# A change to a kernel

A Trainium2 kernel in Tile for eight cores. Each change is traced through the code before it is run; then its result is given, and at the end why.

## The inputs

From the reference program:

~~~python
D_MODEL = 4096
BATCH = 1
SEQ = 256
DEPTH = 1
HEAD_DIM = 128
N_HEADS = D_MODEL // HEAD_DIM
N_HEADS_A = N_HEADS // 2
N_HEADS_B = N_HEADS - N_HEADS_A
D_A = N_HEADS_A * HEAD_DIM
D_B = N_HEADS_B * HEAD_DIM
D_MIX = D_A + D_B
DILATED_PATTERNS = ((128, 1), (512, 4), (2048, 16))
Q_BLOCK = 128
NSA_KV_HEADS = 2
NSA_GROUP = N_HEADS_B // NSA_KV_HEADS
D_KV_B = NSA_KV_HEADS * HEAD_DIM
CMP_BLOCK = 32
CMP_STRIDE = 16
CMP_HIDDEN = 2 * HEAD_DIM
SLC_BLOCK = 64
SLC_TOP = 16
SLC_LOCAL = 2
WIN_B = 512
NORM_EPS = 1e-6
kernel_name = 'hybrid_dilated_nsa_block'
_drawn_inputs = setup_float32
def setup_float32(seed: int = 0) -> dict:
    key = jax.random.key(0)
    ks = jax.random.split(key, 14)
    d_in = sum(_in_widths())
    f = CMP_BLOCK * HEAD_DIM
    nrm = jax.random.normal
    return {
        'x': nrm(ks[0], (BATCH, SEQ, D_MODEL), jnp.float32),
        'norm_g': 1.0 + 0.02 * nrm(ks[1], (DEPTH, D_MODEL), jnp.float32),
        'w_in': nrm(ks[2], (DEPTH, D_MODEL, d_in), jnp.float32) * D_MODEL ** -0.5,
        'cmp_k_pe': 0.1 * nrm(ks[3], (DEPTH, CMP_BLOCK, HEAD_DIM), jnp.float32),
        'cmp_k_w1': nrm(ks[4], (DEPTH, f, CMP_HIDDEN), jnp.float32) * f ** -0.5,
        'cmp_k_w2': nrm(ks[5], (DEPTH, CMP_HIDDEN, HEAD_DIM), jnp.float32) * CMP_HIDDEN ** -0.5,
        'cmp_v_pe': 0.1 * nrm(ks[6], (DEPTH, CMP_BLOCK, HEAD_DIM), jnp.float32),
        'cmp_v_w1': nrm(ks[7], (DEPTH, f, CMP_HIDDEN), jnp.float32) * f ** -0.5,
        'cmp_v_w2': nrm(ks[8], (DEPTH, CMP_HIDDEN, HEAD_DIM), jnp.float32) * CMP_HIDDEN ** -0.5,
        'out_g_a': 1.0 + 0.02 * nrm(ks[9], (DEPTH, D_A), jnp.float32),
        'out_g_b': 1.0 + 0.02 * nrm(ks[10], (DEPTH, D_B), jnp.float32),
        'w_out': nrm(ks[11], (DEPTH, D_MIX, D_MODEL), jnp.float32) * D_MIX ** -0.5,
        'final_g': 1.0 + 0.02 * nrm(ks[12], (D_MODEL,), jnp.float32),
    }
def setup_float32(seed=0):
    import zlib
    import numpy as np
    out = dict(_drawn_inputs(seed))
    spreads = {}
    factors = {'norm_g': 3.205,
     'cmp_k_pe': 8.0,
     'out_g_a': 30.867,
     'out_g_b': 32.096,
     'final_g': 8.297,
     'cmp_v_pe': 5.465}
    for name, (base, spread) in spreads.items():
        noise = np.random.default_rng([zlib.crc32(name.encode()), seed]).standard_normal(out[name].shape)
        drawn = base * np.exp(spread * noise) if base else spread * noise
        out[name] = jnp.asarray(drawn.astype(out[name].dtype))
    for name, factor in factors.items():
        out[name] = (out[name] * factor).astype(out[name].dtype)
    return out
def setup_inputs():
    return {k: jnp.asarray(v).astype(jnp.bfloat16) for k, v in setup_float32(0).items()}
~~~

## The kernel

This version passes the check below.

~~~python
import math
import numpy as np
import concourse.bass as bass
from concourse import mybir
from concourse.libnrt import PhysicalAddress, get_dma_mask_from_physical, logical_to_physical_core_id
F32 = mybir.dt.float32
BF16 = mybir.dt.bfloat16
ALU = mybir.AluOpType
ACT = mybir.ActivationFunctionType
AX = mybir.AxisListType
ET = mybir.EngineType
NEG = -1.0e30
EPS = 1e-6
QA, KA, VA, ZA, QB, KV, ZB, GB = 0, 2048, 4096, 6144, 8192, 10240, 11776, 13824
CORES = ("core_a", "core_b", "hbm")
def input_shard_spec():
    return {
        "x": (None, None, CORES),
        "norm_g": (None, CORES),
        "cmp_k_pe": (None, CORES, None),
        "cmp_k_w1": (None, CORES, None),
        "cmp_v_pe": (None, CORES, None),
        "cmp_v_w1": (None, CORES, None),
        "out_g_a": (None, CORES),
        "out_g_b": (None, CORES),
        "w_out": (None, None, CORES),
        "final_g": (CORES,),
    }
def _slopes():
    sl = (2.0 ** (-8.0 * np.arange(1, 17) / 16)).astype(np.float32).reshape(8, 1, 2)
    return np.ascontiguousarray(np.broadcast_to(sl, (8, 128, 2)))
def kernel(tc, ins, outs):
    nc = tc.nc
    x, w_in, w_out, out = ins["x"], ins["w_in"], ins["w_out"], outs[0]
    sl_np = _slopes()
    sl_d = nc.inline_tensor(sl_np, name="slope_const")
    pe_, dve, act, pool, sp = nc.tensor, nc.vector, nc.scalar, nc.gpsimd, nc.sync
    groups = [list(range(8))]
    with (
        tc.sbuf_pool(name="sb", bufs=1) as sb,
        tc.sbuf_pool(name="wp", bufs=33) as wp,
        tc.sbuf_pool(name="tmp", bufs=3) as tp,
        tc.psum_pool(name="ps", bufs=8) as pp,
        tc.manual_schedule(),
    ):
        def bank(dt=F32):
            t = pp.tile([128, 512 if dt == F32 else 1024], dt, name="bank", tag="bank")
            return t
        xn = sb.tile([128, 2, 512], BF16, name="xn")
        ng = sb.tile([128, 4], BF16, name="ng")
        x_s = [sb.tile([128, 130 if p == 3 else 128], F32, name=f"x_s{p}") for p in range(4)]
        x_all = [sb.tile([128, 8, 130 if p == 3 else 128], F32, name=f"x_all{p}") for p in range(4)]
        idf = sb.tile([128, 128], F32, name="idf")
        idb = sb.tile([128, 128], BF16, name="idb")
        onesb = sb.tile([128, 128], BF16, name="onesb")
        rows = sb.tile([12, 128], BF16, name="rows")
        cols = sb.tile([128, 12], F32, name="cols")
        mA = sb.tile([128, 384], F32, name="mA")
        mC = sb.tile([128, 2, 15], F32, name="mC")
        cend = sb.tile([128, 2, 15], F32, name="cend")
        rvis = sb.tile([128, 2], F32, name="rvis")
        slp = sb.tile([128, 2], F32, name="slp")
        jrow = sb.tile([128, 384], F32, name="jrow")
        mB = sb.tile([128, 384], F32, name="mB")
        biasA = sb.tile([128, 2, 384], F32, name="biasA")
        biasB = sb.tile([128, 2, 384], F32, name="biasB")
        biasC = sb.tile([128, 2, 30], F32, name="biasC")
        warm = sb.tile([128, 512], BF16, name="warm")
        rr = sb.tile([128, 2], F32, name="rr")
        mhalf = sb.tile([128, 2], F32, name="mhalf")
        R = sb.tile([128, 256], F32, name="R")
        gates = sb.tile([128, 2, 6], F32, name="gates")
        w1 = sb.tile([128, 2, 4, 256], BF16, name="w1")
        w2 = sb.tile([128, 2, 2, 128], BF16, name="w2")
        gfin = sb.tile([128, 512], BF16, name="gfin")
        kv_s = sb.tile([128, 2, 192], BF16, name="kv_s")
        kv_all = sb.tile([128, 2, 1536], BF16, name="kv_all")
        kvg = sb.tile([128, 2, 4, 128], BF16, name="kvg")
        kwT = sb.tile([128, 2, 256], BF16, name="kwT")
        cT = sb.tile([128, 2, 2, 272], BF16, name="cT")
        rl = sb.tile([128, 2, 4, 30], BF16, name="rl")
        h_s = sb.tile([128, 120], F32, name="h_s")
        h_all = sb.tile([128, 8, 120], F32, name="h_all")
        kcmpT = sb.tile([128, 15], BF16, name="kcmpT")
        vcmp = sb.tile([128, 128], BF16, name="vcmp")
        qbT = sb.tile([128, 2, 256], BF16, name="qbT")
        qaT = sb.tile([128, 2, 256], BF16, name="qaT")
        kaT = sb.tile([128, 2, 256], BF16, name="kaT")
        va = sb.tile([128, 2, 256], BF16, name="va")
        I32 = mybir.dt.int32
        cntA, dist, dmod = biasA[:, 1, :], biasA[:, 0, :].bitcast(I32), biasB[:].bitcast(I32)
        oT = sb.tile([128, 4, 256], F32, name="oT")
        hitA = oT[:].rearrange("p a c -> p (a c)")[:, 0:384]
        y_s = [sb.tile([128, 130], F32, name=f"y_s{i}") for i in range(4)]
        y_all = [sb.tile([128, 8, 130], F32, name=f"y_all{i}") for i in range(4)]
        rab = sb.tile([128, 2, 2], F32, name="rab")
        tmpo = sb.tile([128, 2, 512], F32, name="tmpo")
        u_s = [sb.tile([128, 258], F32, name=f"u_s{i}") for i in range(2)]
        u_all = [sb.tile([128, 8, 258], F32, name=f"u_all{i}") for i in range(2)]
        shared = [t[:] for t in x_all] + [kv_all[:], h_all[:]] + [t[:] for t in y_all] + [t[:] for t in u_all]
        with tc.collective(replica_groups=groups, shared_outs=shared, sems=14) as cc:
            dve.memset(warm[:], 0.0)
            pool.memset(idf[:], 1.0)
            pool.affine_select(out=idf[:], in_=idf[:], pattern=[[-1, 128]], compare_op=ALU.is_equal,
                               fill=0.0, base=0, channel_multiplier=1)
            pool.tensor_copy(idb[:], idf[:])
            def after(inst, first, reason):
                tc.add_manual_dep(
                    inst.ins, first.ins.name,
                    mybir.DependencyInfo(mybir.DependencyClass.Sync, mybir.DependencyReason.DATA),
                    reason=reason)
            last = []
            DEPTH = 4
            def dma(out_ap, in_ap, paced=True):
                d = sp.dma_start(out=out_ap, in_=in_ap)
                if paced:
                    if len(last) >= DEPTH:
                        after(d, last[-DEPTH], "pace")
                    last.append(d)
                return d
            def kslice(t, i):
                return t.rearrange("(r q p) c -> q p r c", q=4, p=128)[i // 2, :, 4 * (i % 2):4 * (i % 2) + 4, :]
            def wtile():
                return wp.tile([128, 4, 262], BF16, name="wc", tag="wc")
            def wload(c0, i):
                t = wtile()
                dma(t[:, :, 0:256], kslice(w_in[0, :, bass.ds(c0, 256)], i))
                return t
            gcol = ins["norm_g"][0, :].rearrange("(k p) -> p k", p=128)
            act.dma_start(out=ng[:, 0:1], in_=gcol[:, 0:1])
            apid = act.partition_id()
            sp.dma_start(out=xn[:, :, 0:128], in_=x[0, :, 0:128].rearrange("(t p) c -> p t c", p=128))
            sp.dma_start(out=xn[:, :, 128:512], in_=x[0, :, 128:512].rearrange("(t p) c -> p t c", p=128))
            pid = sp.partition_id()
            vpid = dve.partition_id()
            others = {ET.SP: sp.snap((pid + 7) >> 3)}
            vhalf = nc.s_assert_within(vpid >> 2, 0, 1, skip_runtime_bounds_check_because="core index is below 8")
            p256 = sp.snap(pid * 256)
            p192 = sp.snap(pid * 192 + KV)
            wA = [[wtile()], [], [], []]
            last.append(act.dma_start(out=wA[0][0][:, :, 0:256],
                                      in_=kslice(w_in[0, :, bass.ds(act.snap(apid * 192 + KV), 256)], 0)))
            act.dma_start(out=rows[0:2, :], in_=ins["out_g_a"][0, :].rearrange("(k p) -> k p", p=128))
            act.dma_start(out=rows[2:4, :], in_=ins["out_g_b"][0, :].rearrange("(k p) -> k p", p=128))
            act.dma_start(out=rows[4:8, :], in_=ins["cmp_k_pe"][0, :, :])
            act.dma_start(out=rows[8:12, :], in_=ins["cmp_v_pe"][0, :, :])
            qb0 = wtile()
            qsrc = kslice(w_in[0, :, bass.ds(p256 + QB, 256)], 0)
            dma(qb0[:, 0:2, 0:256], qsrc[:, 0:2, :], False)
            sp.dma_start(out=ng[:, 1:4], in_=gcol[:, 1:4])
            wbank = bank()
            def warmup(n):
                for _ in range(n):
                    pe_.matmul(wbank[:], warm[:, 0:128], warm[:], start=True, stop=True)
            warmup(4)
            def xpiece(p):
                tx = bank(BF16)
                for tt in range(2):
                    pe_.transpose(tx[:, tt * 128:(tt + 1) * 128], xn[:, tt, p * 128:(p + 1) * 128], idb[:])
                return dve.tensor_tensor(out=x_s[p][:, 0:128].bitcast(BF16), in0=tx[:, 0:256],
                                         in1=ng[:, p:p + 1].to_broadcast([128, 256]), op=ALU.mult)
            ev0 = xpiece(0)
            warmup(1)
            for p in range(1, 4):
                xpiece(p)
            warmup(3)
            for tt in range(2):
                junk = tp.tile([128, 512], BF16, name="junk", tag="junk")
                act.activation(out=junk[:], in_=xn[:, tt, :], func=ACT.Square,
                               accum_out=x_s[3][:, 128 + tt:129 + tt])
            tpc = bank(BF16)
            def bcast(i, dst, src, pat, dep=None):
                inc = cc.remote_dma_broadcast_einops(dst, src, remote_sem=cc.sems[i], repeat=pat)
                if dep is not None:
                    after(cc.last_trigger, dep, "order on the DMA engines")
                cc.wait_inc(cc.sems[i], inc, acquire=[dst])
            for i in range(8):
                for a, c0 in enumerate((p192, p256 + QB, p256 + KA, p256 + QA)):
                    if i or a > 0:
                        if i == 0 and a == 1:
                            dma(qb0[:, 2:4, 0:256], qsrc[:, 2:4, :])
                            after(last[-1], ev0, "after the first piece")
                            wA[a].append(qb0)
                        else:
                            wA[a].append(wload(c0, i))
                        if i == 4 and a == 1:
                            dma(slp[:], sl_d[bass.ds(pid, 1), :, :].rearrange("o p c -> p (o c)"), False)
            def consts_0():
                pool.memset(onesb[:], 1.0)
                pool.memset(mhalf[:], -0.5)
                pool.iota(jrow[:, 0:128], pattern=[[1, 128]], base=0, channel_multiplier=0,
                          allow_small_or_imprecise_dtypes=True)
                pool.iota(jrow[:, 128:384], pattern=[[1, 256]], base=0, channel_multiplier=0,
                          allow_small_or_imprecise_dtypes=True)
                pool.memset(mB[:], 0.0)
                pool.affine_select(out=mB[:, 0:128], in_=mB[:, 0:128], pattern=[[-1, 128]],
                                   compare_op=ALU.is_ge, fill=NEG, base=0, channel_multiplier=1)
                pool.affine_select(out=mB[:, 128:384], in_=mB[:, 128:384], pattern=[[-1, 256]],
                                   compare_op=ALU.is_ge, fill=NEG, base=128, channel_multiplier=1)
                pool.iota(dist[:, 0:128], pattern=[[-1, 128]], base=1024, channel_multiplier=1)
                pool.iota(dist[:, 128:384], pattern=[[-1, 256]], base=1024 + 128, channel_multiplier=1)
                pool.iota(cend[:], pattern=[[0, 2], [16, 15]], base=31, channel_multiplier=0,
                          allow_small_or_imprecise_dtypes=True)
                pool.memset(mC[:], 0.0)
                pool.affine_select(out=mC[:], in_=mC[:], pattern=[[128, 2], [-16, 15]], compare_op=ALU.is_ge, fill=NEG,
                                   base=-31, channel_multiplier=1)
                pool.memset(rvis[:], 1.0)
                pool.affine_select(out=rvis[:], in_=rvis[:], pattern=[[128, 2]], compare_op=ALU.is_ge, fill=0.0,
                                   base=-31, channel_multiplier=1)
            def xcast(p):
                bcast(p, x_all[p][:], x_s[p][:], "R p c -> S p R c", last_x[(0, 3, 11, 18)[p]] if p else None)
            last_x = list(last)
            xcast(0)
            consts_0()
            seqs = {"va": [], "zb": [], "za": []}
            g0 = sp.snap(pid * 6 + GB)
            for i in range(8):
                seqs["va"].append(wload(p256 + VA, i))
                dma(seqs["va"][i][:, :, 256:262], kslice(w_in[0, :, bass.ds(g0, 6)], i), False)
            dma(w2[:, 0], ins["cmp_k_w2"][0].rearrange("(i p) c -> p i c", p=128))
            dma(w1[:, 0], ins["cmp_k_w1"][0].rearrange("(i p) c -> p i c", p=128))
            dma(w1[:, 1], ins["cmp_v_w1"][0].rearrange("(i p) c -> p i c", p=128))
            for nm, off in (("za", ZA), ("zb", ZB)):
                for i in range(8):
                    seqs[nm].append(wload(p256 + off, i))
                    if nm == "za" and i == 3:
                        dma(w2[:, 1], ins["cmp_v_w2"][0].rearrange("(i p) c -> p i c", p=128))
            wo = []
            korder = [(br, h, r) for br in range(2) for h in range(2) for r in range(8)]
            for n in range(16):
                br, h, r = korder[2 * n]
                t = wtile()
                src = w_out[0, br * 2048:(br + 1) * 2048, :].rearrange("(r h p) c -> h p r c", h=2, p=128)
                dma(t[:].rearrange("p a b -> p (a b)")[:, 0:1024].rearrange("p (a b) -> p a b", a=2),
                    src[h, :, r:r + 2, :])
                wo.append(t)
                if n == 3:
                    dma(gfin[:], ins["final_g"][:].partition_broadcast(128))
            def xk(kt, lo=0, n=256):
                return x_all[kt // 8][:, kt % 8, lo // 2:(lo + n) // 2].bitcast(BF16)
            kvp, qbp, kap, qap = ([bank(), bank()] for _ in range(4))
            def rms_scale(dst, src, n):
                dve.tensor_scalar(out=dst, in0=src, scalar1=1.0 / n, scalar2=EPS, op0=ALU.mult, op1=ALU.add)
                pool.tensor_tensor(out=dst, in0=dst, in1=mhalf[:, 0:dst.shape[1]], op=ALU.pow)
            diag = sb.tile([128, 2, 2, 128], BF16, name="diag")
            rhl = sb.tile([128, 2, 2], F32, name="rhl")
            rhb = sb.tile([128, 2], BF16, name="rhb")
            SC = 128.0 ** -0.5
            for i in range(8):
                for j in range(4):
                    for tt in range(2):
                        pe_.matmul(kvp[tt][:, 0:192], xk(4 * i + j, tt * 128, 128), wA[0][i][:, j, 0:192],
                                   start=(4 * i + j == 0), stop=(4 * i + j == 31))
                if i == 0:
                    pe_.transpose(tpc[:, 0:12], rows[:], idb[0:12, 0:12])
                    dve.tensor_copy(cols[:], tpc[:, 0:12])
                    dve.tensor_scalar(out=cols[:, 0:4], in0=cols[:, 0:4], scalar1=0.5, scalar2=None, op0=ALU.mult)
                if i == 1:
                    dve.tensor_scalar(out=cntA, in0=dist, scalar1=1024.0 + 128.0, scalar2=None, op0=ALU.is_le)
                    for n, m in enumerate((3, 15)):
                        dve.tensor_scalar(out=dmod[:, n, :], in0=dist, scalar1=m, scalar2=None, op0=ALU.bitwise_and)
                        dve.tensor_scalar(out=hitA, in0=dmod[:, n, :], scalar1=0.0, scalar2=None, op0=ALU.is_equal)
                        dve.tensor_tensor(out=cntA, in0=cntA, in1=hitA, op=ALU.add)
                    dve.tensor_scalar(out=mA[:], in0=cntA, scalar1=0.5, scalar2=NEG, op0=ALU.is_lt, op1=ALU.mult)
                    dve.tensor_tensor(out=mA[:], in0=mA[:], in1=mB[:], op=ALU.add)
                    for edge, step in ((1.5, math.log(2.0)), (2.5, math.log(1.5))):
                        dve.tensor_scalar(out=hitA, in0=cntA, scalar1=edge, scalar2=step, op0=ALU.is_gt, op1=ALU.mult)
                        dve.tensor_tensor(out=mA[:], in0=mA[:], in1=hitA, op=ALU.add)
                for a, dst in ((1, qbp), (2, kap), (3, qap)):
                    if i == 7 and a == 3:
                        rp = bank()
                        for tt in range(2):
                            for p in range(2):
                                pe_.matmul(rp[:, tt * 128:(tt + 1) * 128], onesb[:], diag[:, p, tt, :],
                                           start=(p == 0), stop=(p == 1))
                    for j in range(4):
                        for h in range(2):
                            pe_.matmul(dst[h][:, 0:256], wA[a][i][:, j, h * 128:(h + 1) * 128], xk(4 * i + j),
                                       start=(4 * i + j == 0), stop=(4 * i + j == 31))
                    if i == 0 and a == 2:
                        for p in range(1, 4):
                            xcast(p)
                            if p == 1:
                                for t in u_all:
                                    pool.memset(t[:], 0.0)
                    if i == 6 and a == 1:
                        dve.tensor_reduce(out=rr[:], in_=x_all[3][:, :, 128:130].rearrange("p r t -> p t r"),
                                          axis=AX.X, op=ALU.add)
                        rms_scale(rr[:], rr[:], 4096.0)
                        dve.tensor_copy(rhb[:], rr[:])
                        dve.tensor_copy(rhl[:, 0, :], rhb[:])
                        dve.tensor_tensor(out=rhl[:, 1, :], in0=rr[:], in1=rhl[:, 0, :], op=ALU.subtract)
                        for p in range(2):
                            for tt in range(2):
                                dve.tensor_scalar(out=diag[:, p, tt, :], in0=idb[:], scalar1=rhl[:, p, tt:tt + 1],
                                                  scalar2=None, op0=ALU.mult)
                        for h in range(2):
                            dve.scalar_tensor_tensor(out=biasB[:, h, :], in0=jrow[:], scalar=slp[:, h:h + 1], in1=mB[:],
                                                     op0=ALU.mult, op1=ALU.add)
                            dve.scalar_tensor_tensor(out=biasA[:, h, :], in0=jrow[:], scalar=slp[:, h:h + 1], in1=mA[:],
                                                     op0=ALU.mult, op1=ALU.add)
                            dve.scalar_tensor_tensor(out=biasC[:, h, :], in0=cend[:].rearrange("p t c -> p (t c)"), scalar=slp[:, h:h + 1],
                                                 in1=mC[:].rearrange("p t c -> p (t c)"), op0=ALU.mult, op1=ALU.add)
                    if i == 7 and a == 1:
                        for tt in range(2):
                            act.activation(out=kv_s[:, tt, :], in_=kvp[tt][:, 0:192], func=ACT.Copy,
                                           scale=rr[:, tt:tt + 1])
                        bcast(4, kv_all[:].rearrange("p a (r c) -> p a r c", r=8), kv_s[:], "R p a c -> S p a R c")
            dve.tensor_copy(R[:], rp[:, 0:256])
            for h in range(2):
                for dst, src, sc in ((qaT, qap, SC), (kaT, kap, 1.0)):
                    dve.scalar_tensor_tensor(out=dst[:, h, :], in0=src[h][:, 0:256], scalar=sc, in1=R[:],
                                             op0=ALU.mult, op1=ALU.mult)
            for h in range(2):
                dve.scalar_tensor_tensor(out=qbT[:, h, :], in0=qbp[h][:, 0:256], scalar=SC, in1=R[:],
                                         op0=ALU.mult, op1=ALU.mult)
            def wst(nm, h, half, box):
                if half == 0:
                    box[h] = bank()
                for kt in range(16 * half, 16 * half + 16):
                    pe_.matmul(box[h][:, 0:256], seqs[nm][kt // 4][:, kt % 4, h * 128:(h + 1) * 128],
                               xk(kt), start=(kt == 0), stop=(kt == 31))
            def nat_k(nm, j, box):
                for tt in range(2) if j == 0 else ():
                    box[tt] = bank()
                for kt in range(8 * j, 8 * j + 8):
                    for tt in range(2):
                        pe_.matmul(box[tt][:, 0:262], xk(kt, tt * 128, 128), seqs[nm][kt // 4][:, kt % 4, :],
                                   start=(kt == 0), stop=(kt == 31))
            def wst_k(nm, j, box):
                for h in range(2) if j == 0 else ():
                    box[h] = bank()
                for kt in range(8 * j, 8 * j + 8):
                    for h in range(2):
                        pe_.matmul(box[h][:, 0:256], seqs[nm][kt // 4][:, kt % 4, h * 128:(h + 1) * 128],
                                   xk(kt), start=(kt == 0), stop=(kt == 31))
            def s_stage(qT, kT):
                ps = bank()
                pe_.matmul(ps[:, 0:128], qT[:, 0:128], kT[:, 0:128], start=True, stop=True)
                pe_.matmul(ps[:, 128:384], qT[:, 128:256], kT, start=True, stop=True)
                return ps
            def m_stage(ps, bias):
                m = tp.tile([128, 8], F32, name="mm", tag="mm", bufs=7)
                e = tp.tile([128, 384], BF16, name="ee", tag="ee", bufs=6)
                for i, (lo, hi) in enumerate(((0, 128), (128, 384))):
                    t = tp.tile([128, 256], F32, name="sc", tag="sc", bufs=4)
                    dve.tensor_tensor_reduce(out=t[:, 0:hi - lo], in0=ps[:, lo:hi], in1=bias[:, lo:hi], scale=-1.0,
                                             scalar=3.0e38, op0=ALU.add, op1=ALU.min, accum_out=m[:, i:i + 1])
                    act.activation(out=e[:, lo:hi], in_=t[:, 0:hi - lo], func=ACT.Exp, bias=m[:, i:i + 1], scale=-1.0,
                                   accum_out=m[:, 2 + i:3 + i])
                return e, m
            def g_stage(em, gate):
                e, m = em
                p = tp.tile([128, 384], BF16, name="pt", tag="pt", bufs=6)
                dve.reciprocal(out=m[:, 4:6], in_=m[:, 2:4])
                for i, (lo, hi) in enumerate(((0, 128), (128, 384))):
                    if gate is None:
                        dve.tensor_scalar(out=p[:, lo:hi], in0=e[:, lo:hi], scalar1=m[:, 4 + i:5 + i], scalar2=None,
                                          op0=ALU.mult)
                    else:
                        dve.tensor_scalar(out=p[:, lo:hi], in0=e[:, lo:hi], scalar1=m[:, 4 + i:5 + i], scalar2=gate(i),
                                          op0=ALU.mult, op1=ALU.mult)
                return p
            def t_stage(p):
                t = bank(BF16)
                for i in range(3):
                    dst = (0, 1, 2)[i]
                    pe_.transpose(t[:, dst * 128:(dst + 1) * 128], p[:, i * 128:(i + 1) * 128], idb[:])
                pT = tp.tile([128, 384], BF16, name="pT", tag="pT", bufs=6)
                act.activation(out=pT[:], in_=t[:, 0:384], func=ACT.Copy)
                return pT
            def pv_stage(po, pT, v0, v1, first, lastp):
                pe_.matmul(po[:, 0:256], v0, pT[:, 0:256], start=first, stop=False, skip_group_check=True)
                pe_.matmul(po[:, 128:256], v1, pT[:, 256:384], start=False, stop=lastp, skip_group_check=True)
            vab, zab, zbb = {}, {}, {}
            gr = sb.tile([128, 2, 6], F32, name="gr")
            def evac_v(tt):
                act.activation(out=va[:, tt, :], in_=vab[tt][:, 0:256], func=ACT.Copy, scale=rr[:, tt:tt + 1])
                dve.tensor_scalar(out=gr[:, tt, :], in0=vab[tt][:, 256:262], scalar1=rr[:, tt:tt + 1],
                                  scalar2=None, op0=ALU.mult)
            def finish_o(idx, po):
                dve.tensor_copy(oT[:, idx, :], po[:, 0:256])
                sq = tp.tile([128, 256], BF16, name="sq", tag="sq", bufs=2)
                act.activation(out=sq[:], in_=po[:, 0:256], func=ACT.Square)
                return sq
            def ss_stage(idx, sq):
                s = bank()
                for tt in range(2):
                    pe_.matmul(s[:, tt:tt + 1], sq[:, tt * 128:(tt + 1) * 128], onesb[:, 0:1], start=True, stop=True)
                dve.tensor_copy(y_s[idx][:, 128:130], s[:, 0:2])
            def z_fin(idx, box, h):
                gcol = cols[:, idx:idx + 1]
                zs = tp.tile([128, 256], F32, name="zs", tag="zs", bufs=2)
                dve.tensor_tensor(out=zs[:], in0=box[h][:, 0:256], in1=R[:], op=ALU.mult)
                th = tp.tile([128, 256], F32, name="th", tag="th", bufs=2)
                act.activation(out=th[:], in_=zs[:], func=ACT.Tanh, scale=0.5)
                dve.scalar_tensor_tensor(out=th[:], in0=th[:], scalar=1.0, in1=zs[:], op0=ALU.add, op1=ALU.mult)
                dve.scalar_tensor_tensor(out=y_s[idx][:, 0:128].bitcast(BF16), in0=oT[:, idx, :], scalar=gcol, in1=th[:],
                                         op0=ALU.mult, op1=ALU.mult)
                bcast(6 + idx, y_all[idx][:], y_s[idx][:], "R p c -> S p R c")
            def pv_b(psT, pwT, pcT):
                po = bank()
                pv_stage(po, psT, kvg[:, 0, 1, :], kvg[:, 1, 1, :], True, False)
                pv_stage(po, pwT, kvg[:, 0, 3, :], kvg[:, 1, 3, :], False, False)
                pe_.matmul(po[:, 0:256], vcmp[0:15, :], pcT[0:15, :], start=False, stop=True, skip_group_check=True)
                return po
            def c_stage():
                ps = bank()
                for h in range(2):
                    for tt in range(2):
                        pe_.matmul(ps[:, (2 * h + tt) * 15:(2 * h + tt) * 15 + 15], qbT[:, h, tt * 128:(tt + 1) * 128],
                                   kcmpT[:], start=True, stop=True)
                t = sb.tile([128, 4, 15], F32, name="tc")
                mc = sb.tile([128, 3, 4], F32, name="mc")
                ec = sb.tile([128, 4, 15], F32, name="ec")
                pc = sb.tile([128, 4, 15], BF16, name="pc")
                dve.tensor_tensor(out=t[:].rearrange("p a c -> p (a c)"), in0=ps[:, 0:60],
                                  in1=biasC[:].rearrange("p h c -> p (h c)"), op=ALU.add)
                dve.tensor_reduce(out=mc[:, 0, :], in_=t[:], axis=AX.X, op=ALU.max)
                dve.tensor_tensor(out=t[:], in0=t[:], in1=mc[:, 0, :].unsqueeze(2).to_broadcast([128, 4, 15]),
                                  op=ALU.subtract)
                act.activation(out=ec[:], in_=t[:], func=ACT.Exp)
                dve.tensor_reduce(out=mc[:, 1, :], in_=ec[:], axis=AX.X, op=ALU.add)
                dve.reciprocal(out=mc[:, 2, :], in_=mc[:, 1, :])
                dve.tensor_tensor(out=mc[:, 2, :].rearrange("p (h t) -> p h t", h=2),
                                  in0=mc[:, 2, :].rearrange("p (h t) -> p h t", h=2),
                                  in1=gates[:].rearrange("p t (h b) -> p h t b", h=2)[:, :, :, 0], op=ALU.mult)
                dve.tensor_tensor(out=pc[:], in0=ec[:], in1=mc[:, 2, :].unsqueeze(2).to_broadcast([128, 4, 15]),
                                  op=ALU.mult)
                return pc
            def ct_stage(pc):
                t = bank(BF16)
                for i in range(4):
                    pe_.transpose(t[0:15, i * 128:(i + 1) * 128], pc[:, i, :], idb[:])
                pcT = sb.tile([128, 512], BF16, name="pcT")
                act.activation(out=pcT[0:15, :], in_=t[0:15, 0:512], func=ACT.Copy)
                return pcT
            gate = lambda h, b: (lambda tt: gates[:, tt, h * 3 + b:h * 3 + b + 1])
            nat_k("va", 0, vab)
            tk = bank(BF16)
            tkv = tk[:].rearrange("p (a t) -> p a t", a=4)
            for kvi in range(2):
                for g in range(2):
                    for tt in range(2):
                        c0 = kvi * 256 + g * 128
                        pe_.transpose(tkv[:, kvi * 2 + g, tt * 128:(tt + 1) * 128], kv_all[:, tt, c0:c0 + 128], idb[:])
            dve.tensor_copy(cT[:, 0, :, 0:256], tkv[:, 0:2, :])
            act.activation(out=cT[:, 1, :, 0:256], in_=tkv[:, 2:4, :], func=ACT.Copy)
            vgrp = dve.snap(vhalf * 128)
            kvv = kv_all[:].rearrange("p t (i c) -> p t i c", c=256)
            for tt in range(2):
                dve.tensor_copy(kvg[:, tt], kvv[:, tt, 2:6, bass.ds(vgrp, 128)])
            vl = dve.snap(vpid * 4)
            for kvi in range(2):
                dve.tensor_tensor(out=rl[:, kvi].rearrange("p i (g c) -> p g i c", g=2),
                                  in0=cT[:, kvi, :, bass.ds(vl, 240)].rearrange("p g (c s) -> p g s c", s=16)[:, :, 0:4, :],
                                  in1=cols[:, 4 + kvi * 4:8 + kvi * 4].unsqueeze(1).unsqueeze(3).to_broadcast([128, 2, 4, 15]),
                                  op=ALU.add)
            sa0 = s_stage(qaT[:, 0, :], kaT[:, 0, :])
            ea0 = m_stage(sa0, biasA[:, 0])
            nat_k("va", 1, vab)
            sa1 = s_stage(qaT[:, 1, :], kaT[:, 1, :])
            ea1 = m_stage(sa1, biasA[:, 1])
            pa0 = g_stage(ea0, None)
            tk2 = bank(BF16)
            for a, c in ((0, 0), (1, 2)):
                for tt in range(2):
                    pe_.transpose(tk2[:, a * 256 + tt * 128:a * 256 + (tt + 1) * 128], kvg[:, tt, c, :], idb[:])
            act.activation(out=kwT[:].rearrange("p a t -> p (a t)"), in_=tk2[:, 0:512], func=ACT.Copy)
            nat_k("va", 2, vab)
            ss0 = s_stage(qbT[:, 0, :], kwT[:, 0, :])
            es0 = m_stage(ss0, biasB[:, 0])
            pa1 = g_stage(ea1, None)
            pa0T = t_stage(pa0)
            nat_k("va", 3, vab)
            hp = bank()
            for kvi in range(2):
                for half in range(2):
                    o0 = (kvi * 2 + half) * 30
                    for i in range(4):
                        pe_.matmul(hp[:, o0:o0 + 30], w1[:, kvi, i, half * 128:(half + 1) * 128], rl[:, kvi, i, :],
                                   start=(i == 0), stop=(i == 3))
            dve.tensor_copy(h_s[:], hp[:, 0:120])
            bcast(5, h_all[:], h_s[:], "R p c -> S p R c")
            evac_v(0)
            evac_v(1)
            act.activation(out=gates[:], in_=gr[:], func=ACT.Tanh, scale=0.5)
            sw0 = s_stage(qbT[:, 0, :], kwT[:, 1, :])
            ew0 = m_stage(sw0, biasB[:, 0])
            dve.tensor_scalar(out=gates[:], in0=gates[:], scalar1=0.5, scalar2=0.5, op0=ALU.mult, op1=ALU.add)
            g0v = gates[:].rearrange("p t (h b) -> p t h b", h=2)[:, :, :, 0]
            dve.tensor_tensor(out=g0v, in0=g0v, in1=rvis[:].unsqueeze(2).to_broadcast([128, 2, 2]), op=ALU.mult)
            pa1T = t_stage(pa1)
            ps0 = g_stage(es0, gate(0, 1))
            wst_k("za", 0, zab)
            po = bank()
            pv_stage(po, pa0T, va[:, 0, 0:128], va[:, 1, 0:128], True, True)
            sqa0 = finish_o(0, po)
            ss1 = s_stage(qbT[:, 1, :], kwT[:, 0, :])
            es1 = m_stage(ss1, biasB[:, 1])
            pw0 = g_stage(ew0, gate(0, 2))
            ps0T = t_stage(ps0)
            wst_k("za", 1, zab)
            po = bank()
            pv_stage(po, pa1T, va[:, 0, 128:256], va[:, 1, 128:256], True, True)
            sqa1 = finish_o(1, po)
            hh = sb.tile([128, 4, 15], F32, name="hh")
            vg15 = dve.snap(vhalf * 15)
            dve.tensor_reduce(out=hh[:], in_=h_all[:].rearrange("p r (a c) -> p a c r", a=4)[:, :, bass.ds(vg15, 15), :],
                              axis=AX.X, op=ALU.add)
            h2 = sb.tile([128, 4, 15], F32, name="h2")
            hg = sb.tile([128, 4, 15], BF16, name="hg")
            dve.tensor_tensor(out=h2[:], in0=hh[:], in1=hh[:], op=ALU.mult)
            dve.tensor_scalar(out=h2[:], in0=h2[:], scalar1=0.044715, scalar2=1.0, op0=ALU.mult, op1=ALU.add)
            dve.tensor_tensor(out=h2[:], in0=h2[:], in1=hh[:], op=ALU.mult)
            act.activation(out=h2[:], in_=h2[:], func=ACT.Tanh, scale=0.7978845608028654)
            dve.scalar_tensor_tensor(out=hg[:], in0=h2[:], scalar=1.0, in1=hh[:], op0=ALU.add, op1=ALU.mult)
            sw1 = s_stage(qbT[:, 1, :], kwT[:, 1, :])
            ew1 = m_stage(sw1, biasB[:, 1])
            ps1 = g_stage(es1, gate(1, 1))
            ss_stage(0, sqa0)
            pw0T = t_stage(pw0)
            wst_k("za", 2, zab)
            pw1 = g_stage(ew1, gate(1, 2))
            cp = bank()
            for half in range(2):
                pe_.matmul(cp[:, 0:15], w2[:, 0, half, :], hg[:, half, :], start=(half == 0), stop=(half == 1))
            for half in range(2):
                pe_.matmul(cp[0:15, 128:256], hg[:, 2 + half, :], w2[:, 1, half, :], start=(half == 0), stop=(half == 1))
            dve.tensor_scalar(out=kcmpT[:], in0=cp[:, 0:15], scalar1=0.5, scalar2=None, op0=ALU.mult)
            dve.tensor_scalar(out=vcmp[0:15, :], in0=cp[0:15, 128:256], scalar1=0.5, scalar2=None, op0=ALU.mult)
            ss_stage(1, sqa1)
            wst_k("za", 3, zab)
            ps1T = t_stage(ps1)
            pc = c_stage()
            pw1T = t_stage(pw1)
            z_fin(0, zab, 0)
            z_fin(1, zab, 1)
            wst("zb", 0, 0, zbb)
            pcT = ct_stage(pc)
            wst("zb", 0, 1, zbb)
            sqb0 = finish_o(2, pv_b(ps0T, pw0T, pcT[:, 0:256]))
            sqb1 = finish_o(3, pv_b(ps1T, pw1T, pcT[:, 256:512]))
            wst("zb", 1, 0, zbb)
            ss_stage(2, sqb0)
            z_fin(2, zbb, 0)
            ss_stage(3, sqb1)
            wst("zb", 1, 1, zbb)
            z_fin(3, zbb, 1)
            def branch_scale(br):
                s4 = tp.tile([128, 2, 2], F32, name="s4", tag="s4", bufs=2)
                for h in range(2):
                    v = y_all[br * 2 + h][:, :, 128:130]
                    dve.tensor_reduce(out=s4[:, h, :], in_=v.rearrange("p r t -> p t r"), axis=AX.X, op=ALU.add)
                dve.tensor_tensor(out=rab[:, br, :], in0=s4[:, 0, :], in1=s4[:, 1, :], op=ALU.add)
                rms_scale(rab[:, br, :], rab[:, br, :], 2048.0)
            def oproj(br, outs_, hs=(0, 1)):
                for h in hs:
                    for r in range(8):
                        n = (br * 2 + h) * 8 + r
                        wt = wo[n // 2][:].rearrange("p a b -> p (a b)")[:, (n % 2) * 512:(n % 2) * 512 + 512]
                        for tt, dst, lo, hi in outs_:
                            pe_.matmul(dst[:, 0:hi - lo], y_all[br * 2 + h][:, r, tt * 64:(tt + 1) * 64].bitcast(BF16),
                                       wt[:, lo:hi], start=(h == 0 and r == 0), stop=(h == 1 and r == 7))
            cuts = ((0, 0, 256), (0, 256, 512), (1, 0, 320), (1, 320, 512))
            def span(i):
                tt, lo, hi = cuts[i]
                return tt, lo, hi, (slice(0, 1 + hi // 2) if lo == 0 else slice(1 + lo // 2, 258)), (0 if lo == 0 else 257)
            def to_rank0(items):
                for arm in tc.SwitchCoreId([ET.Pool]):
                    rank = arm.logical % 8
                    root = PhysicalAddress.from_phys(
                        logical_to_physical_core_id(arm.logical - rank, arm.node_id_4), node_id=arm.node_id_4)
                    for i in items:
                        tt, lo, hi, sl, c = span(i)
                        cc.remote_dma(u_all[tt][:, rank, sl], u_s[tt][:, sl], remote_sem=cc.sems[10 + i], pid=root.pnc,
                                      routing_id=root.rid,
                                      dma_engine_mask=get_dma_mask_from_physical(arm.pa.phys, root.phys))
                    if rank == 0:
                        for i in items:
                            tt, lo, hi, sl, c = span(i)
                            inc = 0
                            for k in range(8):
                                peer = logical_to_physical_core_id(arm.logical + k, arm.node_id_4)
                                inc += bin(get_dma_mask_from_physical(peer, root.phys)).count("1")
                            cc.wait_inc(cc.sems[10 + i], inc, acquire=[u_all[tt][:, :, sl]])
            us = {}
            def mix(i):
                tt, lo, hi, sl, c = span(i)
                n = hi - lo
                u = us[i] = tp.tile([128, 512], F32, name="u", tag="u", bufs=2)
                dve.scalar_tensor_tensor(out=u[:, 0:n], in0=accb[i][:, 0:n], scalar=rab[:, 1, tt:tt + 1],
                                         in1=tmpo[:, tt, lo:hi], op0=ALU.mult, op1=ALU.add)
            def square(i):
                tt, lo, hi, sl, c = span(i)
                n = hi - lo
                junk = tp.tile([128, 512], BF16, name="junk", tag="junk")
                act.activation(out=junk[:, 0:n], in_=us[i][:, 0:n], func=ACT.Square, accum_out=u_s[tt][:, c:c + 1])
            def gain(i):
                tt, lo, hi, sl, c = span(i)
                dve.tensor_tensor(out=u_s[tt][:, 1 + lo // 2:1 + hi // 2].bitcast(BF16), in0=us[i][:, 0:hi - lo],
                                  in1=gfin[:, lo:hi], op=ALU.mult)
            def tail1(i):
                mix(i)
                square(i)
                gain(i)
            epst = sb.tile([128, 1], F32, name="epst")
            rt = sb.tile([128, 2, 4], F32, name="rt")
            def ss_sum(dst, tt, c):
                dve.tensor_reduce(out=dst, in_=u_all[tt][:, :, c:c + 1].rearrange("p r t -> p t r"), axis=AX.X, op=ALU.add)
            def pre(tt):
                ss_sum(rt[:, tt, 0:1], tt, 0)
                dve.tensor_scalar(out=rt[:, tt, 0:1], in0=rt[:, tt, 0:1], scalar1=1.0 / 4096.0, scalar2=EPS,
                                  op0=ALU.mult, op1=ALU.add)
            def root(tt):
                ss_sum(rt[:, tt, 1:2], tt, 257)
                act.activation(out=rt[:, tt, 2:3], in_=rt[:, tt, 1:2], func=ACT.Sqrt, scale=1.0 / 4096.0,
                               bias=rt[:, tt, 0:1])
            def recip(tt):
                dve.reciprocal(out=rt[:, tt, 3:4], in_=rt[:, tt, 2:3])
            def put(tt, r0, n=2, on_act=False):
                v = u_all[tt][:, r0:r0 + n, 1:257].bitcast(BF16)
                if on_act:
                    act.activation(out=v, in_=v, func=ACT.Copy, scale=rt[:, tt, 3:4])
                else:
                    dve.tensor_scalar(out=v, in0=v, scalar1=rt[:, tt, 3:4], scalar2=None, op0=ALU.mult)
                stores.append((out[0, tt * 128:(tt + 1) * 128, :].rearrange("p (r c) -> p r c", r=8)[:, r0:r0 + n, :], v))
            stores = []
            acca = [bank(), bank()]
            accb = [bank() for _ in range(4)]
            def part(i, hs=(0, 1)):
                tt, lo, hi = cuts[i]
                oproj(1, ((tt, accb[i], lo, hi),), hs)
            def plus_x(tt):
                dve.scalar_tensor_tensor(out=tmpo[:, tt, :], in0=acca[tt][:], scalar=rab[:, 0, tt:tt + 1],
                                         in1=xn[:, tt, :], op0=ALU.mult, op1=ALU.add)
            oproj(0, ((0, acca[0], 0, 512), (1, acca[1], 0, 512)))
            branch_scale(0)
            plus_x(0)
            dve.memset(epst[:], EPS)
            act.activation(out=rt[:, 0, 0:1], in_=epst[:], func=ACT.Sqrt)
            branch_scale(1)
            plus_x(1)
            part(0, (0,))
            part(1, (0,))
            part(0, (1,))
            tail1(0)
            part(1, (1,))
            tail1(1)
            to_rank0((0, 1))
            pre(0)
            part(2)
            mix(2)
            root(0)
            square(2)
            gain(2)
            recip(0)
            put(0, 0, 1)
            put(0, 1, 1, on_act=True)
            part(3)
            tail1(3)
            to_rank0((2, 3))
            put(0, 2)
            put(0, 4, on_act=True)
            put(0, 6)
            pre(1)
            root(1)
            recip(1)
            put(1, 0, 1)
            put(1, 1, 2)
            put(1, 6, on_act=True)
            put(1, 3, 3)
            for arm in tc.Switch(others, 2):
                if arm == 0:
                    for dst, src in stores:
                        sp.dma_start(out=dst, in_=src)
~~~

## The check

Each version is built for the chip and then run in the instruction-level simulator with its race detector on. The run must end, and the outputs must be finite and agree with the reference within bounds. A version can fail by a data race, a semaphore race, a deadlock, NaN or inf, wrong values, a read of memory that it has not written, or a refusal by the build. The simulator fills memory that was never written with NaN and refuses most reads of bytes that still belong to an earlier tile. Tile gives a tile its slot at its first write; tiles of one tag take their slots in the order in which the code first writes them, while other ready work may be reordered; a deadlock over slots is found when the kernel is built. The race detector takes semaphore waits and drains, with what follows from them, as order. Queue order serves between TensorE's matmuls and transposes, except in the row-tile case below; on another engine it does not order a compute instruction's write after an earlier compute instruction's read, whatever the distance. It also counts as data races, when nothing orders them, two engines on one PSUM bank and 32-partition quadrant, reads included; two matmuls from different row tiles of one tiling mode into one bank and quadrant; and two Pool instructions in which different Q7 cores both read or both write the same 16 partitions, the cores being counted from each operand's start partition. A wait on an engine's compute instruction covers its earlier compute instructions. Most reads of SBUF or PSUM bytes last written under another tensor's name are refused, padding included.

## Change 1, to the kernel above

~~~diff
--- before.py
+++ after.py
@@ -126,10 +126,9 @@
                 t = wtile()
                 dma(t[:, :, 0:256], kslice(w_in[0, :, bass.ds(c0, 256)], i))
                 return t
-            gcol = ins["norm_g"][0, :].rearrange("(k p) -> p k", p=128)
-            act.dma_start(out=ng[:, 0:1], in_=gcol[:, 0:1])
             apid = act.partition_id()
             sp.dma_start(out=xn[:, :, 0:128], in_=x[0, :, 0:128].rearrange("(t p) c -> p t c", p=128))
+            sp.dma_start(out=ng[:], in_=ins["norm_g"][0, :].rearrange("(k p) -> p k", p=128))
             sp.dma_start(out=xn[:, :, 128:512], in_=x[0, :, 128:512].rearrange("(t p) c -> p t c", p=128))
             pid = sp.partition_id()
             vpid = dve.partition_id()
@@ -140,14 +139,13 @@
             wA = [[wtile()], [], [], []]
             last.append(act.dma_start(out=wA[0][0][:, :, 0:256],
                                       in_=kslice(w_in[0, :, bass.ds(act.snap(apid * 192 + KV), 256)], 0)))
+            qb0 = wtile()
+            act.dma_start(out=qb0[:, 0:2, 0:256],
+                          in_=kslice(w_in[0, :, bass.ds(act.snap(apid * 256 + QB), 256)], 0)[:, 0:2, :])
             act.dma_start(out=rows[0:2, :], in_=ins["out_g_a"][0, :].rearrange("(k p) -> k p", p=128))
             act.dma_start(out=rows[2:4, :], in_=ins["out_g_b"][0, :].rearrange("(k p) -> k p", p=128))
             act.dma_start(out=rows[4:8, :], in_=ins["cmp_k_pe"][0, :, :])
             act.dma_start(out=rows[8:12, :], in_=ins["cmp_v_pe"][0, :, :])
-            qb0 = wtile()
-            qsrc = kslice(w_in[0, :, bass.ds(p256 + QB, 256)], 0)
-            dma(qb0[:, 0:2, 0:256], qsrc[:, 0:2, :], False)
-            sp.dma_start(out=ng[:, 1:4], in_=gcol[:, 1:4])
             wbank = bank()
             def warmup(n):
                 for _ in range(n):
@@ -178,7 +176,7 @@
                 for a, c0 in enumerate((p192, p256 + QB, p256 + KA, p256 + QA)):
                     if i or a > 0:
                         if i == 0 and a == 1:
-                            dma(qb0[:, 2:4, 0:256], qsrc[:, 2:4, :])
+                            dma(qb0[:, 2:4, 0:256], kslice(w_in[0, :, bass.ds(c0, 256)], 0)[:, 2:4, :])
                             after(last[-1], ev0, "after the first piece")
                             wA[a].append(qb0)
                         else:
@@ -251,7 +249,7 @@
                     for tt in range(2):
                         pe_.matmul(kvp[tt][:, 0:192], xk(4 * i + j, tt * 128, 128), wA[0][i][:, j, 0:192],
                                    start=(4 * i + j == 0), stop=(4 * i + j == 31))
-                if i == 0:
+                if i == 1:
                     pe_.transpose(tpc[:, 0:12], rows[:], idb[0:12, 0:12])
                     dve.tensor_copy(cols[:], tpc[:, 0:12])
                     dve.tensor_scalar(out=cols[:, 0:4], in0=cols[:, 0:4], scalar1=0.5, scalar2=None, op0=ALU.mult)
~~~

### Trace

1. Hunks in order.
 - Hunk 1: `gcol` and the act load of `ng[:, 0:1]` go. One sp load fills `ng[:]` (128×4 bf16), between the two `xn` loads.
 - Hunk 2: `qb0 = wtile()` moves up by some lines. Its first half is loaded on act with `act.snap(apid * 256 + QB)`. `qsrc` and the sp load of `ng[:, 1:4]` go.
 - Hunk 3: the second half of `qb0` takes its source from `c0`.
 - Hunk 4: the `tpc` transpose and the `cols` evacuation move from `if i == 0` to `if i == 1`; PSUM tag "bank", bufs=8.

2. Hunk 1: is every byte of `ng` written before `xpiece` reads it? The core's `norm_g` shard is 4096/8 = 512 values, and `(k p) -> p k` with p=128 gives [128, 4], the shape of `ng[:]`. The readers are `ng[:, p:p+1]` for p = 0..3, all covered. Tile orders the read after the DMA. The other `gcol`, in `z_fin`, is defined locally there, so no name dangles.

3. Hunk 2: is the act load legal and right? Source columns are pid*256 + 8192, the value of `p256 + QB`. `kslice(..., 0)[:, 0:2, :]` gives [128, 2, 256], and the destination `qb0[:, 0:2, 0:256]` matches. It is a plain bf16 copy from ACT, which is an HWDGE issuer. The wc order is still `wA[0][0]`, then `qb0`; both are first written on act in that order, so the ring of 33 keeps its sequence.

4. Hunk 3: at i=0, a=1, `c0` is `p256 + QB`, so quarters 2:4 carry the same data as before. The first half and the second half are disjoint bytes of one tile. `after(last[-1], ev0, ...)` still names the DMA just issued. The matmuls on `wA[1][0]` have the two DMAs as producers, each matmul the one that loads its quarter `j`.

5. Hunk 4: are `rows` and `cols` in time? `rows` is filled by four act DMAs before the transpose. `cols` is first read for `rl`, after the projection loop, and in `z_fin`. Data order holds. `cols[:, 0:4]` is still halved straight after the copy. What remains is the bank that `tpc` needs.

6. Banks by first write, as before the change. `wbank` takes slot 0 and the four `tx` tiles take 1–4. In trip i=0 `kvp[0]` and `kvp[1]` take 5 and 6, and `tpc` takes 7. Then `qbp`, `kap` and `qap` need six slots: `wbank` and the four `tx` are finished, giving five, and `tpc`, released after `dve.tensor_copy(cols[:], tpc[:, 0:12])`, gives the sixth. That is exactly eight live accumulators, with no spare.

7. Banks after the change. `tpc = bank()` is still called early, but a slot is taken only at the first write, now in trip 1. In trip 0: `kvp` takes 5 and 6, the first `qbp` takes 7, and the other five take 0–4 as `wbank` and the `tx` tiles are released. At the end of trip 0 live tiles are `kvp` 2, `qbp` 2, `kap` 2, `qap` 2 = 8 of 8. In trip 1 the `kvp` matmuls for kt 4–7 run, then `pe_.transpose(tpc[:, 0:12], ...)` asks for a ninth.

8. Can any of the eight be released first? `kvp` stops at `4 * i + j == 31`, which is i=7, and is read at `if i == 7 and a == 1`. `qbp`, `kap` and `qap` also stop at 31 and are read after the loop, with `R`. Every release needs TensorE matmuls of trips 2 to 7. Those stand behind the transpose on the TensorE queue, and the kernel runs under `tc.manual_schedule()`, so that queue keeps the code's order. The transpose waits for a bank; the bank waits for matmuls after the transpose. This is a closed cycle.

9. Could a bank be free for another reason? `pp` has `bufs=8`, `bank` always uses tag "bank", and each tile is a full 2 KiB bank: 512 fp32 or 1024 bf16. The Trainium skill's PSUM page gives eight 2 KiB banks per partition, so there is no ninth. `rp` in trip 7 fits only because `kvp` has been evacuated by then; trip 1 has no such release.

10. Weighing: the DMA moves in hunks 1 to 3 close on shapes and on recorded dependencies. The moved transpose asks for a ninth live bank while all eight accumulations are open, on every run. The build's slot allocation should meet this before any simulation. The scheduler cannot let trips 2–7's `kvp` matmuls pass the transpose, since `manual_schedule` keeps the code's order on the TensorE queue. The forecast is a deadlock over PSUM slots.

Verdict before the run: it deadlocks (chance of passing: 4 in 100).

### Result

The version deadlocked.

~~~text
concourse.bass_interp.DeadlockException: Deadlock detected!
Tile bank_223 (needed by I-460, InstMatmult from kernel.py::253) is waiting for a slot of tag 'bank' (without tag= or offset=, a tile's tag is its name) of pool 'ps' (bufs=8); all of that tag's slots are held by bank_401, bank_402, bank_403, bank_404, bank_405, bank_406, bank_407, bank_408.
Tile wc_326 (needed by I-327, InstDMACopy from kernel.py::115) is waiting for a slot of tag 'wc' (without tag= or offset=, a tile's tag is its name) of pool 'wp' (bufs=33); all of that tag's slots are held by wc_231, wc_233, wc_235, wc_237, wc_239, wc_241, wc_243, wc_245, wc_247, wc_249, wc_251, wc_253, wc_255, wc_258, wc_260, wc_262, wc_264, wc_266, wc_268, wc_270, wc_272, wc_274, wc_276, wc_278, wc_280, wc_282, wc_284, wc_308, wc_311, wc_314, wc_317, wc_320, wc_323.
If the tiles on a line above must be live at the same time, raise bufs= for their tag or give some of them another tag.
Core 0, ins I-328, InstDMACopy from kernel.py::115 deadlocked waiting for instruction I-327, InstDMACopy from kernel.py::115 to start in instruction I-328
Core 0, ins I-330, InstDMACopy from kernel.py::115 deadlocked waiting for instruction I-327, InstDMACopy from kernel.py::115 to start in instruction I-330
Core 0, ins I-336, InstDMACopy from kernel.py::115 deadlocked waiting for instruction I-330, InstDMACopy from kernels/tile_ow
~~~

## Trying a fix

Steps 7 and 8 found it. Line 253 is the moved `pe_.transpose(tpc...)`, so bank_223 is `tpc`; bank_401 to bank_408 are `kvp`, `qbp`, `kap` and `qap`, open until trip 7. wc_326 likely only follows. The repair must let `tpc` come and go before `qap[1]`.

~~~diff
--- before.py
+++ after.py
@@ -250,5 +250,5 @@
                         pe_.matmul(kvp[tt][:, 0:192], xk(4 * i + j, tt * 128, 128), wA[0][i][:, j, 0:192],
                                    start=(4 * i + j == 0), stop=(4 * i + j == 31))
-                if i == 1:
+                if i == 0:
                     pe_.transpose(tpc[:, 0:12], rows[:], idb[0:12, 0:12])
                     dve.tensor_copy(cols[:], tpc[:, 0:12])
~~~

In trip 0 `tpc` takes the bank after `kvp`, and its evacuation to `cols` needs no later matmul, so the last accumulator gets its bank, as in the passing version. The four `rows` loads now follow the `qb0` load on act, which waits for nothing later. The moved loads keep shapes, data and tile order; a hidden fault there is the small remaining risk. Chance of passing: 95 in 100.

The patched version passed the check.

The run confirms that returning the transpose to trip 0 cures the deadlock; the patched version was not run on a chip. It gives up the change's wait of one trip for `rows` and keeps the DMA moves; it is the starting kernel with hunks 1 to 3 alone, so this run tested them by themselves. The cause's "must let `tpc` come and go before `qap[1]`" is too strong: in trip 7 `kvp` is evacuated, `rp` takes one bank, and `cols` is first read after the loop.

## Why change 1 failed

The deciding rule is Tile's: a tile gets its slot at its first write, not at the `bank()` call. The count of live tiles comes from the code. In the passing kernel the transpose came in trip 0, before `qbp`, `kap` and `qap` were written, and `dve.tensor_copy(cols[:], tpc[:, 0:12])` released its bank without needing any later matmul.

On a chip. The build stops while the instructions are being ordered, so no program exists and nothing reaches a chip.

The trace in hindsight. The right cause was reached, and steps 6 to 8 decided it. The message settles the doubt left in step 10: later matmuls did not pass the transpose. It does not confirm the exact slot numbers in steps 6 and 7, and the outcome does not rest on them. The trace did not foresee the second, `wc` wait, which went away with the first. It named no second fault, and the DMA moves of hunks 1 to 3 also stand in the patched version, which passed.

To carry over. When a tile's first write is moved, across a loop trip or within one, count the live tiles of its tag at the new place, and ask whether any of them can be released without instructions queued behind that write.
